# A change to a kernel

A Trainium2 kernel in raw Bass. Each change is traced through the code before it is run; then its result is given, and at the end why.

## The inputs

From the reference program:

~~~python
D_MODEL = 1024
BATCH = 1
SEQ = 512
DEPTH = 1
HEAD_DIM = 64
SCALE = HEAD_DIM ** -0.5
EPS = 1e-6
NEG = -1e30
DIL_PAIRS = ((128, 1), (512, 4), (2048, 16))
N_DIL_GROUPS = len(DIL_PAIRS)
HEADS_A = 8
WIDTH_A = N_DIL_GROUPS * HEADS_A * HEAD_DIM
OUT_A = HEADS_A * HEAD_DIM
ROT_DIM_A = HEAD_DIM // 4
THETA_PARTIAL = 500000.0
HEADS_B_Q = 8
HEADS_B_KV = 2
WIDTH_B_Q = HEADS_B_Q * HEAD_DIM
WIDTH_B_KV = HEADS_B_KV * HEAD_DIM
OUT_B = WIDTH_B_Q
Q_BLOCK = 128
GRID_W = 64
THETA_AXIAL = 10000.0
N_BRANCHES = 2
IN_COLS = 3 * WIDTH_A + WIDTH_B_Q + 2 * WIDTH_B_KV + N_BRANCHES * D_MODEL
N_EXPERTS = 32
TOP_K = 4
D_FF = 1024
SWIGLU_LIMIT = 7.0
SWIGLU_ALPHA = 1.702
EXPERT_BLOCK = 128
DEPTH_2 = 2
CHUNK = 64
NEG_INF = -1e30
N_BRANCH = 3
BR_WIDTH = 512
SGU_BLOCK = 128
SGU_GROUPS = 8
SGU_GROUP_DIM = BR_WIDTH // SGU_GROUPS
MLA_HEADS = 8
MLA_NOPE = 64
MLA_ROPE = 32
MLA_V = 64
MLA_QK = MLA_NOPE + MLA_ROPE
MLA_Q_RANK = 256
MLA_KV_RANK = 128
ROPE_BASE = 10000.0
def setup_inputs(seed=0):
    out = dict(first_inputs(seed))
    for name, value in second_inputs(seed + 1).items():
        if name != "x":
            out[name + "_2"] = value
    return out
def setup_inputs(seed=0):
    import zlib
    import numpy as np
    out = dict(_drawn_inputs(seed))
    spreads = {}
    factors = {'b_gate': 6.055,
     'kn_a': 4.745,
     'qn_b': 3.036,
     'b_gate_up': 3.193,
     'b_down': 3.562,
     'sgu_ln_b_2': 5.314,
     'mla_q_norm_g_2': 5.081,
     'mla_kv_norm_g_2': 3.425}
    for name, (base, spread) in spreads.items():
        noise = np.random.default_rng([zlib.crc32(name.encode()), seed]).standard_normal(out[name].shape)
        drawn = base * np.exp(spread * noise) if base else spread * noise
        out[name] = __import__('jax').numpy.asarray(drawn.astype(out[name].dtype))
    for name, factor in factors.items():
        out[name] = (out[name] * factor).astype(out[name].dtype)
    return out
~~~

## The kernel

This version passes the check below. Parts that the changes do not touch are left out, as marked.

~~~python
from contextlib import ExitStack
import numpy as np
import concourse.bass as bass
from concourse import mybir
P = 128
S = 512
TT = S // P
D = 1024
E = 64
EPS = 1e-6
NEG = -1e30
ATT_SCALE = E ** -0.5
DILATIONS = ((128, 1), (512, 4), (2048, 16))
GRID_W = 64
NE, TOPK = 32, 4
LIMIT, ALPHA = 7.0, 1.702
MAXBLK = S * TOPK // P + NE
MLA_SCALE = 96 ** -0.5
F32 = mybir.dt.float32
BF16 = mybir.dt.bfloat16
I32 = mybir.dt.int32
# ... lines 22 to 35 left out
WIDE = S + 2 * P
def window_masks():
# ... lines 38 to 40 left out
    cols = []
# ... lines 42 to 65 left out
class At(dict):
    def of(self, name):
        return self.get(name, 0)
    def step(self, by, times=1):
        for k, v in by.items():
            self[k] = self.of(k) + times * v
    def inside(self, i, by):
        c = At(self)
        for k, v in by.items():
            c[k] = self.of(k) + i * v
        return c
def build(nc, A, out):
    ctx = ExitStack()
    with ctx:
# ... lines 80 to 85 left out
        X, HT, W, CON = 0, 4096, 8192, 12288
# ... lines 87 to 92 left out
        GAINS = off
        off += 512
        MASKA = off
# ... lines 96 to 99 left out
        SC = off
        PTS = SC + 3072
        QST = PTS + 1536
        SM = QST + 1536
# ... lines 104 to 109 stand in the diff
            return AR[p0:p0 + p, o:o + a * b].rearrange("p (a b) -> p a b", a=a)
        def v3(o, a, b, c, p=P, p0=0):
            return AR[p0:p0 + p, o:o + a * b * c].rearrange("p (a b c) -> p a b c", a=a, b=b)
        def dyn(o, n, p=P, p0=0):
            return AR[p0:p0 + p, bass.ds(o, n)]
        ident = v(CO["ident"], P)
# ... lines 116 to 122 stand in the diff
                 "h2_out logit_mm top_rdy top_exp sel_rdy pos_mm addr_rdy list_in listed lists_in gathered gmat_rdy table_rdy "
                 "slot_in ch0 ch1 ch2 ch3 ch4 ch5 ch_free xt xt_free gu_rdy gu_out act_g sig_g act_rdy rows_out "
                 "y_rdy rsc_rdy tok_rdy scattered bdown_in comb0 comb1 comb2 comb3 fin_mm x_out "
                 "ws_in ws_rdy sgu_mm sgu_in ln_sd lat_ms lat_sd lat_rdy "
                 "bias_rows0 bias_rows1 seen post_ms post_sd "
# ... lines 128 to 134 stand in the diff
            return count + BASE
        def apart(eng, count):
            if not isinstance(count, int):
                eng.sem_inc(SEM["seen"])
        V, AC, G, PE = nc.vector, nc.scalar, nc.gpsimd, nc.tensor
        ENG = {"pe": PE, "act": AC, "dve": V, "pool": G}
        def fence(who, eng, c):
            ENG[who].drain().then_inc(SEM[who + "_done"], 1)
            for other in ("pe", "act", "dve", "pool"):
                if other != who:
                    eng.wait_ge(SEM[other + "_done"], c.of("fence") + 1)
                    apart(eng, c.of("fence") + 1)
            c["fence"] = c.of("fence") + 1
        def sp_after(sp, c):
            for other in ("pe", "act", "dve", "pool"):
# ... lines 150 to 157 stand in the diff
            def sp(self, sp, c):
                c["fence"] = c.of("fence") + 1
                if self.of_sp:
                    self.of_sp(sp, c)
                self.done(c)
            def pe(self, pe, c):
                fence("pe", pe, c)
                if self.of_pe:
                    self.of_pe(pe, c)
                self.done(c)
            def act(self, act, c):
                fence("act", act, c)
                if self.of_act:
                    self.of_act(act, c)
                self.done(c)
            def dve(self, dve, c):
                fence("dve", dve, c)
                if self.of_dve:
                    self.of_dve(dve, c)
                self.done(c)
            def pool(self, pool, c):
                fence("pool", pool, c)
                if self.of_pool:
                    self.of_pool(pool, c)
                self.done(c)
        def tr_pe(pe, c, k, ins):
            n = c.of("tr") + k
            pe.wait_ge(SEM["tr_free"], up(n - 3))
# ... lines 186 to 191 left out
            last.then_inc(SEM["tr"], 1)
        def tr_out(eng, who, c, k, dst, cnt, m=P):
# ... lines 194 to 201 left out
                V.tensor_copy(dst, src).then_inc(SEM["tr_free"], 1)
        def dense_sp(sp, c, k, src):
            T = c.of("T") + k
            for h in range(2):
                for dst, s_ in [src(h)]:
                    if h == 0:
                        sp.wait_ge(SEM["w0_free"], up(T))
                        apart(sp, T)
                    else:
                        sp.wait_ge(SEM["mm"], up(4 * T))
                        apart(sp, 4 * T)
                    sp.dma_start(dst, s_).then_inc(SEM["w0_in" if h == 0 else "w1_in"], 16)
        def dense_pe(pe, c, k, lhsT, kt, ncols, before=None, moving=None):
            T = c.of("T") + k
            for h in range(2):
                pe.wait_ge(SEM["w0_in" if h == 0 else "w1_in"], 16 * T + 16)
                apart(pe, 16 * T + 16)
                for tt in range(TT):
                    if h == 0:
                        pe.wait_ge(SEM["ev"], up(4 * T + tt - 3))
# ... lines 222 to 243 left out
        def rows(ap2d, kt, h, c0, ncols):
            src = ap2d.rearrange("(k p) n -> p k n", p=P)[:, h * (kt // 2):(h + 1) * (kt // 2), bass.ds(c0, ncols)]
# ... lines 246 to 264 stand in the diff
                    if tt + 1 < TT:
                        square(tt + 1)
                    act.wait_ge(SEM["norm_ms"], up(c.of("norm_ms") + tt + 1))
                    apart(act, c.of("norm_ms") + tt + 1)
                    AC.activation(sd[:, tt:tt + 1], ss[:, tt:tt + 1], ACT.Sqrt).then_inc(SEM["norm_sd"], 1)
# ... lines 270 to 273 left out
            def dve_(dve, c):
                def mean(tt):
                    dve.wait_ge(SEM["norm_sq"], up(c.of("norm_sq") + tt + 1))
                    apart(dve, c.of("norm_sq") + tt + 1)
                    m = ss[:, tt:tt + 1]
                    V.tensor_scalar(m, m, 1.0 / D, EPS, ALU.mult, ALU.add).then_inc(SEM["norm_ms"], 1)
                dve.wait_ge(SEM["grow_in"], 16 * c.of("grow") + 16)
                apart(dve, 16 * c.of("grow") + 16)
                mean(0)
                for tt in range(TT):
                    if tt + 1 < TT:
                        mean(tt + 1)
                    dve.wait_ge(SEM["norm_sd"], up(c.of("norm_sd") + tt + 1))
                    apart(dve, c.of("norm_sd") + tt + 1)
                    V.reciprocal(sd[:, tt:tt + 1], sd[:, tt:tt + 1])
                    V.drain()
# ... lines 290 to 302 stand in the diff
            w = nb * 2 * half
            cu = v(QST, nh * w).rearrange("p (h b) -> p h b", h=nh)
# ... lines 305 to 320 left out
        def qk_tile(k, cfg, prev):
            nh = cfg["nh"]
            def pe_(pe, c):
# ... lines 324 to 329 left out
            def act_(act, c):
# ... lines 331 to 344 left out
            def dve_(dve, c):
# ... lines 346 to 359 left out
                    V.tensor_tensor(st, st, cfg["gain"](c, k).unsqueeze(1).to_broadcast([P, nh, E]), ALU.mult)
# ... lines 361 to 368 left out
        w_in = A["w_in"]
# ... lines 370 to 379 left out
                "gain": lambda c, k: dyn(GAINS + (c.of("tile") + k) * E, E)}
# ... lines 381 to 383 left out
        cfgKB = {"nh": 2, "ncols": 256, "rope": RB, "cnt": 1,
# ... lines 385 to 387 left out
                 "gain": lambda c, k: v(GAINS + 7 * E, E)}
# ... lines 389 to 407 stand in the diff
                    qb[who](eng, c)
                    kb[who](eng, c)
                    if who == "pe":
                        for tt in range(TT):
                            eng.wait_ge(SEM["qk_ready"], up(c.of("qk_ready") + 28 + tt + 1))
                            apart(eng, c.of("qk_ready") + 28 + tt + 1)
                            tr_pe(eng, c, 28 + tt, cfgKB["ins"](tt))
                    if who == "act":
# ... lines 416 to 428 stand in the diff
            def v_pe(pe, c):
# ... lines 430 to 438 left out
            def v_dve(dve, c):
                dve.wait_ge(SEM["mask_in"], 32)
            return heads, Stage({"T": 3}, sp=v_sp, pe=v_pe, act=v_act, dve=v_dve)
        def attention(a):
            wide = a.get("wide")
            units = 4 * TT
            room = WIDE if wide else S
            tiles_of = [a["W"](i) // P for i in range(TT)]
            groups_of = [-(-2 * nt // 4) for nt in tiles_of]
            first_group = [sum(groups_of[x % TT] for x in range(u)) for u in range(units + 1)]
            KC = {"u": units, "g": first_group[units], "pairs": 4, "biased": 4 if a.get("sp") else 0}
# ... lines 450 to 456 stand in the diff
                return v(SM + 128 + 8 * o + 2 * (u % 4) + s, n)
            def pe_(pe, c):
                def scores(u):
                    p, i = u // TT, u % TT
                    pe.wait_ge(SEM["sm"], up(c.of("u") + (u if wide else u - 1)))
# ... lines 462 to 467 left out
                def turn(u):
# ... lines 469 to 497 left out
            def act_(act, c):
# ... lines 499 to 519 left out
            def dve_(dve, c):
                def top(u):
# ... lines 522 to 533 left out
                    V.tensor_scalar(stat(0, u, 0, 2), stat(2, u, 0, 2), -a["scale"], None, ALU.mult).then_inc(SEM["sm"], 1)
# ... lines 535 to 543 left out
                def finish(p):
                    dve.wait_ge(SEM["pv"], up(c.of("u") + TT * (p + 1)))
                    a["finish"](p, PS[:, 6 + p % 2]).then_inc(SEM["o_done"], 1)
# ... lines 547 to 558 left out
        def attention_first():
            maskb = v(MASKA, MW // 2).bitcast(BF16)
            def scores(p, s, i):
# ... lines 562 to 565 left out
                return [(q_of(0), k_of(0, 0, S), 0, S), (q_of(1), k_of(1, i * P, P), S, P),
                        (q_of(2), k_of(2, i * P, P), S + P, P)]
# ... lines 568 to 577 stand in the diff
                                 "mask": lambda p, s, i: v(CO["zeros"], S)})
            return dilated, grouped
        def transpose_stage(items, residues=False):
# ... lines 581 to 593 left out
            def pe_(pe, c):
                for k, tt, q, src, dst in units():
                    tr_pe(pe, c, k, [src[:, tt, (4 * q + a) * P:(4 * q + a + 1) * P] for a in range(4)])
            def dve_(dve, c):
                for k, tt, q, src, dst in units():
                    if k % 2 == 1:
                        dve.wait_ge(SEM["tr_free"], up(c.of("tr") + k))
                        apart(dve, c.of("tr") + k)
                        tr_out(dve, "dve", c, k, place(dst, q, tt), 4)
            def act2(act, c):
                for k, tt, q, src, dst in units():
                    if k % 2 == 0:
                        act.wait_ge(SEM["tr_free"], up(c.of("tr") + k))
# ... lines 607 to 609 left out
        def merge_stage(B, nbr, yT, w_branch, w_gate, gate_bias, gb_at):
            merged = v2(B + 4096 + (2048 if nbr == 3 else 0), TT, D)
            base = B + 4096 + (2048 if nbr == 3 else 0)
# ... lines 613 to 625 stand in the diff
                    c = c0.inside(n, KC)
                    for b in range(nbr):
                        dense_pe(pe, c, 2 * b, lambda kk, tt: yT[b][:, kk, tt * P:(tt + 1) * P], 4, 512)
                        dense_pe(pe, c, 2 * b + 1, lambda kk, tt: hT[:, kk, tt * P:(tt + 1) * P], 8, 512)
            def act_(act, c0):
                for n in range(0, 2):
                    c = c0.inside(n, KC)
                    for b in range(nbr):
                        for tt in range(TT):
                            act.wait_ge(SEM["mm"], up(unit(c, 2 * b, tt)))
                            apart(act, unit(c, 2 * b, tt))
                            act.wait_ge(SEM["applied"], up(c.of("sig") + (4 * b + tt - 3 if b else 0)))
                            apart(act, c.of("sig") + (4 * b + tt - 3 if b else 0))
                            AC.activation(v(PJ + 512 * tt, 512), PS[:, tt], ACT.Copy).then_inc(SEM["ev"], 1)
                        for tt in range(TT):
                            act.wait_ge(SEM["sig_in"], up(c.of("sig") + 4 * b + tt + 1))
# ... lines 642 to 644 left out
            def dve_(dve, c0):
                V.memset(v(base, 4096), 0.0)
                V.drain()
                dve.wait_ge(SEM["gb_in"], 16 * c0.of("gb") + 16)
                apart(dve, 16 * c0.of("gb") + 16)
                for n in range(0, 2):
                    c = c0.inside(n, KC)
                    for b in range(nbr):
# ... lines 653 to 658 left out
                        def apply(tt):
                            dve.wait_ge(SEM["sig_out"], up(c.of("sig") + 4 * b + tt + 1))
# ... lines 661 to 668 left out
                        for tt in range(TT):
                            logits(tt)
                            if tt:
# ... lines 672 to 690 stand in the diff
                    for tt in range(TT):
                        dve.wait_ge(SEM["mm"], up(unit(c, 0, tt)))
# ... lines 693 to 702 stand in the diff
        def router_stage():
            lg, mx, ix, e4, idxf = (v2(R, TT, NE), v2(R + 128, TT, 8), v2(R + 160, TT, 8),
# ... lines 705 to 709 left out
            Gm = v2(R + 1536, TT, NE)
            addrf = v(R + 1664, 16)
# ... lines 712 to 719 stand in the diff
                sp.dma_start(v(BT, 512), A["b_gate_up_T"]).then_inc(SEM["slot_in"], 16)
                sp.wait_ge(SEM["slot_in"], 64)
                sp.dma_start(LIST.rearrange("(p n) o -> p (n o)", p=P), sent).then_inc(SEM["list_in"], 16)
            def pe_(pe, c):
                pe.wait_ge(SEM["slot_in"], 64)
# ... lines 725 to 741 left out
            def act_(act, c):
# ... lines 743 to 746 left out
            def dve_(dve, c):
                dve.wait_ge(SEM["slot_in"], 64)
# ... lines 749 to 839 left out
            def pool_(pool, c):
                pool.wait_ge(SEM["addr_rdy"], up(1))
                pool.wait_ge(SEM["list_in"], 16)
                for a_ in range(16):
# ... lines 844 to 850 stand in the diff
        ch = [v2(BIG + 4096 * q, 8, 512) for q in range(4)] + [v2(BIG + 4096 * q, 4, D) for q in (4, 5)]
        def expert_stage():
# ... lines 853 to 860 left out
            HB = P // 2
            def nblocks(eng):
                return eng.value_load(v(NBLK, 1, 1).bitcast(I32), min_val=1, max_val=MAXBLK)
            def entry(eng, at, j, hi):
                return eng.value_load(AR[0:1, bass.ds(j + at, 1)].bitcast(I32), min_val=0, max_val=hi)
# ... lines 866 to 871 stand in the diff
                nb = nblocks(sp)
                with sp.Fori(0, nb) as j:
                    e = entry(sp, BE, j, NE - 1)
                    for q in range(6):
                        sp.wait_ge(SEM["ch_free"], up(6 * j + q + 1))
                        apart(sp, 6 * j + q + 1)
                        sp.dma_start(v(BIG + 4096 * q, 4096), A["w_experts"][bass.ds(e, 1), q].rearrange("o p n -> p (o n)")).then_inc(SEM[f"ch{q}"], 16)
            def pe_(pe, c):
# ... lines 880 to 883 left out
                def gather_T(n, free=0):
                    pe.wait_ge(SEM["gathered"], 16 * n)
# ... lines 886 to 952 left out
            def act_(act, c):
# ... lines 954 to 988 left out
            def dve_(dve, c):
# ... lines 990 to 996 left out
                with dve.Fori(0, nb) as j:
# ... lines 998 to 1005 left out
                    for h in range(2):
                        g, u, s_ = v2(GS_, 4, P), v2(US_, 4, P), v2(SG_, 4, P)
# ... lines 1008 to 1027 left out
            def pool_(pool, c):
# ... lines 1029 to 1068 left out
        def combine_stage():
            BD = W
            def sp_(sp, c):
                sp_after(sp, c)
                sp.dma_start(v(BD, D, NE), A["b_down"]).then_inc(SEM["bdown_in"], 16)
                for tt in range(TT):
                    sp.dma_start(v(BIG + 4096 * tt, 4096),
                                 YD[tt * 512:(tt + 1) * 512, :].rearrange("(p k) d -> p (k d)", k=4)).then_inc(
                                     SEM[f"comb{tt}"], 16)
            def pe_(pe, c):
# ... lines 1079 to 1084 left out
            def dve_(dve, c):
# ... lines 1086 to 1096 left out
        def output_stage():
            def sp_(sp, c):
                sp_after(sp, c)
                sp.dma_start(out.rearrange("b (u r) d -> u (b r) d", r=4), x3).then_inc(SEM["x_out"], 16)
                sp.wait_ge(SEM["x_out"], 16)
            return Stage({}, sp=sp_)
        YA, YB, YC = BIG, BIG + 2048, BIG + 4096
        def wl(name):
# ... lines 1105 to 1125 stand in the diff
                sp0(sp, c)
            def pe_(pe, c):
# ... lines 1128 to 1134 left out
            def act_(act, c):
# ... lines 1136 to 1156 left out
            def dve_(dve, c):
# ... lines 1158 to 1192 left out
                                    v(SM + 32 + 2 * q, 2).unsqueeze(2).to_broadcast([P, 2, 256]), ALU.add)
                V.drain()
# ... lines 1195 to 1204 stand in the diff
                sp_after(sp, c)
                sp.dma_start(v(LROW, 384), A["mla_norms"][bass.ds(c.of("layer"), 1)].rearrange("o w -> (o w)").partition_broadcast(P)).then_inc(
                    SEM["bdown_in"], 16)
                sp0(sp, c)
            def act_(act, c):
# ... lines 1210 to 1224 left out
                for tt in range(TT):
                    act.wait_ge(SEM["tr"], up(c.of("tr") + tt + 1))
# ... lines 1227 to 1229 left out
                    AC.activation(v(CKVT + tt * P, P), PS[:, 4 + tt, 256:384], ACT.Copy).then_inc(SEM["tr_free"], 1)
            def dve_(dve, c):
# ... lines 1232 to 1258 left out
            def pe_(pe, c):
                pe0(pe, c)
                for tt in range(TT):
# ... lines 1262 to 1268 stand in the diff
                    dense_sp(sp, c, n, lambda h: rows(uq(c), 2, h, n * 384, 384))
                for n in range(2):
# ... lines 1271 to 1298 left out
            raised = Stage({"T": 4}, sp=sp2, pe=pe2, act=act2, dve=dve2)
            def heads():
# ... lines 1301 to 1309 left out
            def copy3(who, par):
                def run(eng, c):
                    for k, tt, hq, src, dst in heads():
                        if k % 2 == par:
                            eng.wait_ge(SEM["tr_free"], up(c.of("tr") + k))
# ... lines 1315 to 1317 left out
            turned = Stage({"tr": 16}, pe=pe3, act=copy3("act", 0), dve=copy3("dve", 1))
            def W_(i):
                return P * (i + 1)
# ... lines 1321 to 1328 stand in the diff
                "mask": lambda p, s, i: v(CO["chunk_mask"] + S - W_(i), W_(i))})
# ... lines 1330 to 1339 stand in the diff
                    for tt in range(TT):
                        act.wait_ge(SEM["mm"], up(unit(c, k, tt)))
# ... lines 1342 to 1347 left out
                            AC.activation(v(YC + 512 * tt, 512), PS[:, tt], ACT.Sigmoid).then_inc(SEM["ev"], 1)
            def dve_(dve, c):
# ... lines 1350 to 1356 stand in the diff
                return v(SC + 5120 + 256 * s, 256)
            def bias_at(p, s):
                return SC + 3072 + 1024 * (p % 2) + 512 * s
            def biases(pool, c0):
                for p in range(4):
                    if p > 1:
                        pool.wait_ge(SEM["sm"], up(c0.of("u") + 4 * (p - 1)))
                    for s in range(2):
                        pool.wait_ge(SEM[f"bias_rows{s}"], 16 * (c0.of("biased") + p) + 16)
# ... lines 1366 to 1372 left out
            def rows_of(sp, c0):
                sp_after(sp, c0)
                for p in range(4):
                    if p:
                        sp.wait_ge(SEM["biased"], up(c0.of("biased") + p))
                    for s in range(2):
                        src = A["rel_rows"][c0.of("layer") * 8 + 2 * p + s]
                        sp.dma_start(raw(s), src).then_inc(SEM[f"bias_rows{s}"], 16)
# ... lines 1381 to 1401 stand in the diff
                    for tt in range(TT):
# ... lines 1403 to 1407 left out
                        if n == 1:
                            act.wait_ge(SEM["post_ms"], up(c.of("post_ms") + tt + 1))
# ... lines 1410 to 1417 stand in the diff
                    apart(dve, unit(c, 1, tt))
                    V.tensor_tensor(s_, sq[:, tt:tt + 1], sq[:, 4 + tt:5 + tt], ALU.add)
                    V.drain()
                    V.tensor_scalar(s_, s_, 1.0 / D, EPS, ALU.mult, ALU.add).then_inc(SEM["post_ms"], 1)
                    dve.wait_ge(SEM["post_sd"], up(c.of("post_sd") + tt + 1))
# ... lines 1423 to 1434 stand in the diff
            BIG, 2, [v2(OA, 4, S), v2(OB, 4, S)], lambda c, b: A["w_proj_a"] if b == 0 else A["w_proj_b"],
            (lambda c: w_in, 5376), lambda c: A["b_gate"], BIG + 16384)
        out_1 = out_stage(mT, lambda c: A["w_out"])
        norm_ffn = norm_stage(lambda c: A["norm_ffn_g"], BIG, want_h2=True)
        route = router_stage()
        experts = expert_stage()
        combine = combine_stage()
        norm_pre = norm_stage(lambda c: A["pre_g_2"][bass.ds(c.of("layer"), 1)].rearrange("o w -> (o w)"), LB, natural=True)
        gating = sgu_stage()
        latents, raised, turn_latent, latent_attention = latent_stages()
        heads_2, chunk_attention = chunk_stages()
        YT = [v2(LB, 4, S), v2(YB, 4, S), v2(YC, 4, S)]
        turn_2 = transpose_stage([(v2(YA, TT, 512), YT[0], 4)])
        merge_2, turn_merged_2, mT2 = merge_stage(
            LB, 3, YT, lambda c, b: A["w_branch_2"][bass.ds(c.of("layer"), 1)].rearrange("o n c d -> (o n) c d")[b],
            (w2, 4512), lambda c: A["gate_b_2"][bass.ds(c.of("layer"), 1)].rearrange("o w -> (o w)"), SC)
        out_2 = out_post_stage(mT2, wl("w_out_2"), LB)
# ... lines 1452 to 1460 left out
        def _(sp):
            c = At()
            load.sp(sp, c)
# ... lines 1464 to 1472 stand in the diff
            route.sp(sp, c)
            experts.sp(sp, c)
            combine.sp(sp, c)
# ... lines 1476 to 1490 stand in the diff
            output.sp(sp, c)
# ... lines 1492 to 1649 left out
def kernel(**inputs):
# ... lines 1651 to 1654 left out
    A = {k: nc.dram_tensor(f"in_{k}", a.shape, mybir.dt.from_np(a.dtype), kind="ExternalInput").ap() for k, a in m.items()}
# ... lines 1656 to 1659 left out
~~~

## The check

Each version is built for the chip and then run in the instruction-level simulator with its race detector on. The run must end, and the outputs must be finite and agree with the reference within bounds. A version can fail by a data race, a semaphore race, a deadlock, NaN or inf, wrong values, a read of memory that it has not written, or a refusal by the build. The simulator fills memory that was never written with NaN and refuses most reads of bytes that still belong to an earlier tile. The race detector takes semaphore waits and drains, with what follows from them, as order. Queue order serves between TensorE's matmuls and transposes, except in the row-tile case below; on another engine it does not order a compute instruction's write after an earlier compute instruction's read, whatever the distance. It also counts as data races, when nothing orders them, two engines on one PSUM bank and 32-partition quadrant, reads included; two matmuls from different row tiles of one tiling mode into one bank and quadrant; and two Pool instructions in which different Q7 cores both read or both write the same 16 partitions, the cores being counted from each operand's start partition. A wait on an engine's compute instruction covers its earlier compute instructions. Most reads of SBUF or PSUM bytes last written under another tensor's name are refused, padding included.

## Change 1, to the kernel above

~~~diff
--- before.py
+++ after.py
@@ -104,6 +104,7 @@
         GROW = SM + 1024
         BIG = GROW + 1536
         LB = BIG + 6144
+        POST = MASKA
         def v(o, n, p=P, p0=0):
             return AR[p0:p0 + p, o:o + n]
         def v2(o, a, b, p=P, p0=0):
@@ -116,7 +117,7 @@
         x3 = v2(X, TT, D)
         hT = v2(HT, 8, S)
         Wh = [v2(W, 4, 512), v2(W + 2048, 4, 512)]
-        names = ("const_in mask_in grow_in norm_sq norm_ms norm_sd norm_h tr tr_free "
+        names = ("x0_in x1_in x2_in x3_in post_in gains_in const_in mask_in grow_in norm_sq norm_ms norm_sd norm_h tr tr_free "
                  "w0_in w1_in w0_free mm ev qk_ms qk_sd qk_ready "
                  "biased qk sm p_rdy normed pt_rdy pt_free pv o_done "
                  "gb_in sig_in sig_out applied "
@@ -128,7 +129,7 @@
                  "pe_done act_done dve_done pool_done").split()
         SEM = {n: ctx.enter_context(nc.semaphore(n)) for n in names}
         BASE = 16
-        FROM_ZERO = set("const_in mask_in grow_in w0_in w1_in h2_out gb_in list_in listed lists_in gathered slot_in ch0 ch1 ch2 "
+        FROM_ZERO = set("x0_in x1_in x2_in x3_in post_in gains_in const_in mask_in grow_in w0_in w1_in h2_out gb_in list_in listed lists_in gathered slot_in ch0 ch1 ch2 "
                         "ch3 ch4 ch5 scattered bdown_in comb0 comb1 comb2 comb3 x_out ws_in bias_rows0 "
                         "bias_rows1 seen pe_done act_done dve_done pool_done".split())
         def up(count):
@@ -150,8 +151,9 @@
                 sp.wait_ge(SEM[other + "_done"], c.of("fence"))
                 apart(sp, c.of("fence"))
         class Stage:
-            def __init__(self, counts, sp=None, pe=None, act=None, dve=None, pool=None):
+            def __init__(self, counts, sp=None, pe=None, act=None, dve=None, pool=None, lead=None):
                 self.counts = counts
+                self.lead = lead
                 self.of_sp, self.of_pe, self.of_act, self.of_dve, self.of_pool = sp, pe, act, dve, pool
             def done(self, c):
                 c.step(self.counts)
@@ -246,19 +248,19 @@
             return Wh[h][:, 0:kt // 2, 0:ncols], src
         def in_order(dst, tt):
             return dst.rearrange("p a (u r) -> p a r u", r=4)[:, :, tt]
-        def norm_stage(gain, HB, want_h2=False, natural=False):
+        def norm_stage(gain, HB, want_h2=False, natural=False, first=False):
             ss = v(SM, 4)
             sd = v(SM + 4, 4)
             hb = v2(HB, TT, D)
             def sp_(sp, c):
-                sp_after(sp, c)
-                sp.dma_start(v(GROW, D), gain(c).partition_broadcast(P)).then_inc(SEM["grow_in"], 16)
                 if want_h2:
                     sp.wait_ge(SEM["norm_h"], up(c.of("norm_h") + 4))
                     apart(sp, c.of("norm_h") + 4)
                     sp.dma_start(H2D.rearrange("(t p) d -> p t d", p=P), hb).then_inc(SEM["h2_out"], 16)
             def act_(act, c):
                 def square(tt):
+                    if first:
+                        act.wait_ge(SEM[f"x{tt}_in"], 16)
                     AC.activation(hb[:, tt], x3[:, tt], ACT.Square, accum_out=ss[:, tt:tt + 1]).then_inc(SEM["norm_sq"], 1)
                 square(0)
                 for tt in range(TT):
@@ -290,13 +292,17 @@
                     V.scalar_tensor_tensor(hb[:, tt], x3[:, tt], sd[:, tt:tt + 1], v(GROW, D),
                                            ALU.mult, ALU.mult).then_inc(SEM["norm_h"], 1)
             def pe_(pe, c):
+                if first:
+                    pe.wait_ge(SEM["const_in"], 16)
                 for tt in range(TT):
                     pe.wait_ge(SEM["norm_h"], up(c.of("norm_h") + tt + 1))
                     apart(pe, c.of("norm_h") + tt + 1)
                     for q in range(2):
                         tr_pe(pe, c, 2 * tt + q, [hb[:, tt, (4 * q + a) * P:(4 * q + a + 1) * P] for a in range(4)])
+            def lead(sp, c):
+                sp.dma_start(v(GROW, D), gain(c).partition_broadcast(P)).then_inc(SEM["grow_in"], 16)
             return Stage({"norm_sq": 4, "norm_ms": 4, "norm_sd": 4, "norm_h": 4, "grow": 1, "tr": 8},
-                  sp=sp_, act=act_, dve=dve_, pe=pe_)
+                  sp=sp_, act=act_, dve=dve_, pe=pe_, lead=lead)
         ST = [v(SC + 512 * tt, 512) for tt in range(TT)]
         SQ = [v(PTS + 512 * (tt % 2), 512) for tt in range(TT)]
         def rotate(dst, src, tc, ts, nh, nb, half, paired=False):
@@ -389,19 +395,23 @@
         QKC = {"tr": 4, "T": 1, "qk_ms": 4, "qk_sd": 4, "qk_ready": 4, "tile": 1}
         def constants():
             def sp_(sp, c):
-                sp.dma_start(x3, A["x"].rearrange("b (t p) d -> p (b t) d", p=P)).then_inc(SEM["const_in"], 16)
+                for tt in range(TT):
+                    sp.dma_start(x3[:, tt], A["x"][0, tt * P:(tt + 1) * P]).then_inc(SEM[f"x{tt}_in"], 16)
+                norm_mix.lead(sp, c)
                 sp.dma_start(v(CON, NCONST), A["consts"]).then_inc(SEM["const_in"], 16)
-                sp.dma_start(v(GAINS, 512), A["qk_gains"].partition_broadcast(P)).then_inc(SEM["const_in"], 16)
+                heads_1.lead(sp, c)
+                sp.dma_start(v(GAINS, 512), A["qk_gains"].partition_broadcast(P)).then_inc(SEM["gains_in"], 16)
                 sp.dma_start(v(RVAL, 16).bitcast(I32), A["assignment"]).then_inc(SEM["mask_in"], 16)
                 sp.dma_start(v(MASKA, MW // 2).bitcast(BF16), A["masks"]).then_inc(SEM["mask_in"], 16)
-            def any_(eng, c):
-                eng.wait_ge(SEM["const_in"], 48)
-            return Stage({}, sp=sp_, pe=any_, act=any_, dve=any_, pool=any_)
+            return Stage({}, sp=sp_)
         def project_first():
             first, inner = qk_tile(0, cfgA, None), qk_tile(0, cfgA, cfgA)
             qb, kb = qk_tile(6, cfgQB, cfgA), qk_tile(7, cfgKB, cfgQB)
             def qk_program(who):
                 def run(eng, c):
+                    if who == "dve":
+                        eng.wait_ge(SEM["const_in"], 16)
+                        eng.wait_ge(SEM["gains_in"], 16)
                     first[who](eng, c)
                     for i in range(1, 6):
                         inner[who](eng, c.inside(i, QKC))
@@ -416,13 +426,15 @@
                         for tt in range(TT):
                             tr_out(eng, "act", c, 28 + tt, cfgKB["dst"](c, 7, tt), 1)
                 return run
+            def lead(sp, c):
+                dense_sp(sp, c, 0, lambda h: rows(w_in, 8, h, 0, 512))
             def sp_(sp, c):
-                for i in range(0, 6):
+                for i in range(1, 6):
                     dense_sp(sp, c.inside(i, QKC), 0, lambda h: rows(w_in, 8, h, i * 512, 512))
                 dense_sp(sp, c, 6, lambda h: rows(w_in, 8, h, 4608, 512))
                 dense_sp(sp, c, 7, lambda h: rows(w_in, 8, h, 5120, 256))
             heads = Stage({k: 8 * n for k, n in QKC.items()}, sp=sp_, pe=qk_program("pe"), act=qk_program("act"),
-                  dve=qk_program("dve"))
+                  dve=qk_program("dve"), lead=lead)
             def v_sp(sp, c):
                 for i in range(0, 3):
                     dense_sp(sp, c.inside(i, {"T": 1}), 0, lambda h: rows(w_in, 8, h, i * 512 + 3072, 512))
@@ -450,7 +462,7 @@
             def prob(u, s):
                 return SC + room * (2 * (u % 3) + s)
             def turn_at(u):
-                return W + 2 * room * (u % 2)
+                return a["turn"][u % 2]
             def score_bank(u, s):
                 return 2 * s if wide else 2 * (u % 2) + s
             def stat(o, u, s, n=1):
@@ -568,10 +580,10 @@
             def value(p, s, i, q):
                 g, tile = (0, q) if q < TT else (q - TT + 1, i)
                 return v(VA + tile * 1536 + g * 512 + p * P + s * E, E)
-            dilated = attention({"wide": True, "scale": ATT_SCALE, "W": lambda i: WIDE, "scores": scores, "value": value,
+            dilated = attention({"turn": (QST, BIG + 25600), "wide": True, "scale": ATT_SCALE, "W": lambda i: WIDE, "scores": scores, "value": value,
                                  "finish": lambda p, ps: V.tensor_copy(v(OA + p * 512, S), ps),
                                  "mask": lambda p, s, i: maskb[:, i * WIDE:(i + 1) * WIDE]})
-            grouped = attention({"scale": ATT_SCALE, "W": lambda i: S,
+            grouped = attention({"turn": (PTS, PTS + 1024), "scale": ATT_SCALE, "W": lambda i: S,
                                  "scores": lambda p, s, i: [(v(QBT + p * 512 + i * P, P, E, E * s), v(KBT, S, E, E * s), 0, S)],
                                  "value": lambda p, s, i, q: v(VB + q * P + s * E, E),
                                  "finish": lambda p, ps: V.tensor_copy(v(OB + p * 512, S), ps),
@@ -613,13 +625,16 @@
             PJ = base + 8192
             GS = PJ + 2048
             KC = {"T": 2 * nbr, "sig": 4 * nbr}
+            def lead(sp, c0):
+                dense_sp(sp, c0, 0, lambda h: rows(w_branch(c0, 0), 4, h, 0, 512))
             def sp_(sp, c0):
                 sp_after(sp, c0)
                 sp.dma_start(v(gb_at, nbr * D), gate_bias(c0).partition_broadcast(P)).then_inc(SEM["gb_in"], 16)
                 for n in range(0, 2):
                     c = c0.inside(n, KC)
                     for b in range(nbr):
-                        dense_sp(sp, c, 2 * b, lambda h: rows(w_branch(c0, b), 4, h, n * 512, 512))
+                        if n + b:
+                            dense_sp(sp, c, 2 * b, lambda h: rows(w_branch(c0, b), 4, h, n * 512, 512))
                         dense_sp(sp, c, 2 * b + 1, lambda h: rows(w_gate[0](c0), 8, h, n * 512 + w_gate[1] + b * D, 512))
             def pe_(pe, c0):
                 for n in range(0, 2):
@@ -672,19 +687,20 @@
                                 apply(tt - 1)
                         apply(TT - 1)
                         V.drain()
-            merge = Stage({"T": 4 * nbr, "sig": 8 * nbr, "gb": 1}, sp=sp_, pe=pe_, act=act_, dve=dve_)
+            merge = Stage({"T": 4 * nbr, "sig": 8 * nbr, "gb": 1}, sp=sp_, pe=pe_, act=act_, dve=dve_, lead=lead)
             turned = v2(base + 4096, 8, S)
             return merge, transpose_stage([(merged, turned, 8)], residues=nbr == 3), turned
         def out_products(mT, w_out):
+            def lead(sp, c0):
+                dense_sp(sp, c0, 0, lambda h: rows(w_out(c0), 8, h, 0, 512))
             def sp_(sp, c0):
-                for n in range(0, 2):
-                    dense_sp(sp, c0.inside(n, {"T": 1}), 0, lambda h: rows(w_out(c0), 8, h, n * 512, 512))
+                dense_sp(sp, c0, 1, lambda h: rows(w_out(c0), 8, h, 512, 512))
             def pe_(pe, c0):
                 for n in range(0, 2):
                     dense_pe(pe, c0.inside(n, {"T": 1}), 0, lambda kk, tt: mT[:, kk, tt * P:(tt + 1) * P], 8, 512)
-            return sp_, pe_
+            return lead, sp_, pe_
         def out_stage(mT, w_out):
-            sp_, pe_ = out_products(mT, w_out)
+            lead, sp_, pe_ = out_products(mT, w_out)
             def dve_(dve, c0):
                 for n in range(0, 2):
                     c = c0.inside(n, {"T": 1})
@@ -693,10 +709,10 @@
                         apart(dve, unit(c, 0, tt))
                         xs = dyn(X + tt * D + n * 512, 512)
                         V.tensor_tensor(xs, xs, PS[:, tt], ALU.add).then_inc(SEM["ev"], 1)
-            return Stage({"T": 2}, sp=sp_, pe=pe_, dve=dve_)
+            return Stage({"T": 2}, sp=sp_, pe=pe_, dve=dve_, lead=lead)
         R = SC
         GATES, GT, BT = R + 2560, R + 2624, R + 3200
-        WR = BIG + 8192
+        WR = R + 3712
         TAB = QST
         LISTS = TT * NE
         BE, BCOL, NBLK, FEW = SM + 64, SM + 128, SM + 192, SM + 256
@@ -712,8 +728,8 @@
             addr = v(R + 1696, 16).bitcast(I32)
             brow = v(R + 1728, NE)
             gates = v2(GATES, TT, 4)
-            sent = v(BIG + 12288, S * NE // P).bitcast(I32)
-            def sp_(sp, c):
+            sent = v(R + 3968, S * NE // P).bitcast(I32)
+            def lead(sp, c):
                 sp.dma_start(v2(WR, 8, NE), A["w_router"].rearrange("(k p) e -> p k e", p=P)).then_inc(SEM["slot_in"], 16)
                 sp.dma_start(brow, A["b_router"].partition_broadcast(P)).then_inc(SEM["slot_in"], 16)
                 sp.dma_start(sent, A["nobody"]).then_inc(SEM["slot_in"], 16)
@@ -844,7 +860,7 @@
                     G.indirect_dma_start(out=LIST, out_offset=bass.IndirectOffsetOnAxis(ap=addr.bitcast(U32)[:, a_:a_ + 1], axis=0),
                                          in_=v(RVAL, 16).bitcast(I32)[:, a_:a_ + 1], in_offset=None).then_inc(SEM["listed"], 16)
                 pool.wait_ge(SEM["listed"], 16 * 16)
-            return Stage({}, sp=sp_, pe=pe_, act=act_, dve=dve_, pool=pool_)
+            return Stage({}, pe=pe_, act=act_, dve=dve_, pool=pool_, lead=lead)
         XG, XT, AT_, Y_, GS_, US_, SG_ = HT, HT + 1024, HT + 2048, W, W + 1024, W + 1536, W + 2048
         GU_ = HT + 3072
         RSC, TOK, BCUR, ALLR, ALLT = W + 2561, W + 2562, W + 2564, W + 2592, W + 2592 + TT * NE
@@ -866,6 +882,7 @@
             def sp_(sp, c):
                 sp.wait_ge(SEM["listed"], 16 * 16)
                 sp_after(sp, c)
+                norm_pre.lead(sp, c)
                 sp.dma_start(lists.rearrange("p (b e) -> p b e", e=NE),
                              LIST.rearrange("(b p e) o -> p b (e o)", p=P, e=NE)).then_inc(SEM["lists_in"], 16)
                 sp.wait_ge(SEM["table_rdy"], up(1))
@@ -1105,21 +1122,28 @@
             return lambda c: A[name][bass.ds(c.of("layer"), 1)].rearrange("o a b -> (o a) b")
         w2 = wl("w_in_2")
         def dense_hT(k0, cols, across=()):
+            def lead(sp, c):
+                dense_sp(sp, c, k0, lambda h: rows(w2(c), 8, h, *cols[0]))
             def sp_(sp, c):
                 for k, (c0, n) in enumerate(cols):
-                    dense_sp(sp, c, k0 + k, lambda h: rows(w2(c), 8, h, c0, n))
+                    if k:
+                        dense_sp(sp, c, k0 + k, lambda h: rows(w2(c), 8, h, c0, n))
             def pe_(pe, c):
                 for k, (c0, n) in enumerate(cols):
                     dense_pe(pe, c, k0 + k, lambda kk, tt: hT[:, kk, tt * P:(tt + 1) * P], 8, n,
                              moving=(lambda kk: hT[:, kk]) if k in across else None)
-            return sp_, pe_
+            return lead, sp_, pe_
         def sgu_stage():
             U, Vv, Z, WS, SCR, ROW = (LB + o for o in (0, 2048, 4096, 6144, 7168, 9216))
-            sp0, pe0 = dense_hT(0, [(0, 512), (512, 512), (1024, 512)])
+            lead, sp0, pe0 = dense_hT(0, [(0, 512), (512, 512), (1024, 512)])
             st = v(SM, 16)
             def sp_(sp, c):
                 sp_after(sp, c)
                 l = c.of("layer")
+                sp.dma_start(v(POST, D), A["post_g_2"][bass.ds(l, 1)].rearrange("o w -> (o w)").partition_broadcast(P)).then_inc(
+                    SEM["post_in"], 16)
+                if l == 0:
+                    norm_pre.lead(sp, c.inside(1, {"layer": 1}))
                 sp.dma_start(v2(WS, 8, P), A["sgu_w_T"][bass.ds(l, 1)].rearrange("o s g t -> s (o g) t")).then_inc(SEM["ws_in"], 16)
                 sp.dma_start(v(ROW, 1024), A["sgu_ln"][bass.ds(l, 1)].rearrange("o w -> (o w)").partition_broadcast(P)).then_inc(SEM["ws_in"], 16)
                 sp.dma_start(v(SM + 32, 8), A["sgu_b_T"][bass.ds(l, 1)].rearrange("o t g -> t (o g)")).then_inc(SEM["ws_in"], 16)
@@ -1195,10 +1219,10 @@
                 for tt in range(TT):
                     ya = v(YA + 512 * tt, 512).rearrange("p (g c) -> p g c", g=8)
                     V.tensor_tensor(ya, ya, v3(SCR, 8, TT, E)[:, :, tt], ALU.mult)
-            return Stage({"T": 3}, sp=sp_, pe=pe_, act=act_, dve=dve_)
+            return Stage({"T": 3}, sp=sp_, pe=pe_, act=act_, dve=dve_, lead=lead)
         QM, KV, DN, CQT, CKVT, LROW, MQT, MKT = (LB + o for o in (0, 3072, 8192, 9856, 10880, 11392, 11776, 15872))
         def latent_stages():
-            sp0, pe0 = dense_hT(0, [(1536, 416), (1952, 512)], across=(1,))
+            lead, sp0, pe0 = dense_hT(0, [(1536, 416), (1952, 512)], across=(1,))
             st = v(SM, 8)
             dn = v2(DN, TT, 416)
             def sp_(sp, c):
@@ -1262,7 +1286,7 @@
                     pe.wait_ge(SEM["lat_rdy"], up(4 * c.of("layer") + tt + 1))
                     apart(pe, 4 * c.of("layer") + tt + 1)
                     tr_pe(pe, c, tt, [dn[:, tt, a * P:(a + 1) * P] for a in range(3)])
-            latents = Stage({"T": 2, "tr": 4}, sp=sp_, act=act_, dve=dve_, pe=pe_)
+            latents = Stage({"T": 2, "tr": 4}, sp=sp_, act=act_, dve=dve_, pe=pe_, lead=lead)
             uq, ukv = wl("mla_w_uq_2"), wl("mla_w_ukv_2")
             def sp2(sp, c):
                 for n in range(2):
@@ -1321,8 +1345,7 @@
             def finish(p, ps):
                 o = v(YB + p * 512, S)
                 return V.tensor_tensor(o, ps, o, ALU.mult)
-            return latents, raised, turned, attention({
-                "scale": MLA_SCALE, "W": W_, "finish": finish,
+            return latents, raised, turned, attention({"turn": (PTS, PTS + 1024), "scale": MLA_SCALE, "W": W_, "finish": finish,
                 "scores": lambda p, s, i: [(v(MQT + s * 512 + p * 1024 + i * P, P, 96),
                                             v(MKT + s * 512 + p * 1024, W_(i), 96), 0, W_(i))],
                 "value": lambda p, s, i, q: v(KV + q * 1280 + p * 320 + s * 160 + 96, E),
@@ -1330,10 +1353,9 @@
         CQK, CV = LB, LB + 4096
         def chunk_stages():
             c0s = 1952 + 512
-            sp0, pe_ = dense_hT(0, [(c0s, 512), (c0s + 512, 512), (c0s + 1024, 512), (c0s + 1536, 512)],
+            lead, sp0, pe_ = dense_hT(0, [(c0s, 512), (c0s + 512, 512), (c0s + 1024, 512), (c0s + 1536, 512)],
                                 across=(0, 1, 3))
             def sp_(sp, c):
-                sp_after(sp, c)
                 sp0(sp, c)
             def act_(act, c):
                 for k in range(4):
@@ -1350,7 +1372,7 @@
                 dve.wait_ge(SEM["ev"], up(unit(c, 3, 3)))
                 apart(dve, unit(c, 3, 3))
                 V.tensor_tensor(v(YC, 2048), v(YC, 2048), v(SC, 2048), ALU.mult)
-            heads = Stage({"T": 4}, sp=sp_, pe=pe_, act=act_, dve=dve_)
+            heads = Stage({"T": 4}, sp=sp_, pe=pe_, act=act_, dve=dve_, lead=lead)
             def W_(i):
                 return P * (i + 1)
             def raw(s):
@@ -1381,21 +1403,17 @@
             def finish(p, ps):
                 o = v(YC + p * 512, S)
                 return V.tensor_tensor(o, ps, o, ALU.mult)
-            return heads, attention({
-                "scale": ATT_SCALE, "W": W_, "finish": finish, "pool": biases, "sp": rows_of,
+            return heads, attention({"turn": (LB + 6144, LB + 7168), "scale": ATT_SCALE, "W": W_, "finish": finish, "pool": biases, "sp": rows_of,
                 "scores": lambda p, s, i: [(v(CQK + p * 512 + i * P, P, E, E * s),
                                             v(CQK + 2048 + p * 512, W_(i), E, E * s), 0, W_(i))],
                 "value": lambda p, s, i, q: v(CV + q * 512 + p * P + s * E, E),
                 "mask": lambda p, s, i: v(bias_at(p, s) + S - W_(i), W_(i))})
         def out_post_stage(mT, w_out, YO):
-            products_sp, pe_ = out_products(mT, w_out)
+            lead, products_sp, pe_ = out_products(mT, w_out)
             st = v(SM, 4)
             sq = v(SM + 8, 8)
             yo = v2(YO, TT, D)
             def sp_(sp, c):
-                sp_after(sp, c)
-                sp.dma_start(v(GROW, D), A["post_g_2"][bass.ds(c.of("layer"), 1)].rearrange("o w -> (o w)").partition_broadcast(P)).then_inc(
-                    SEM["grow_in"], 16)
                 products_sp(sp, c)
             def act_(act, c):
                 for n in range(2):
@@ -1410,8 +1428,7 @@
                             apart(act, c.of("post_ms") + tt + 1)
                             AC.activation(st[:, tt:tt + 1], st[:, tt:tt + 1], ACT.Sqrt).then_inc(SEM["post_sd"], 1)
             def dve_(dve, c):
-                dve.wait_ge(SEM["grow_in"], 16 * c.of("grow") + 16)
-                apart(dve, 16 * c.of("grow") + 16)
+                dve.wait_ge(SEM["post_in"], 16 * c.of("layer") + 16)
                 for tt in range(TT):
                     s_ = st[:, tt:tt + 1]
                     dve.wait_ge(SEM["ev"], up(unit(c, 1, tt)))
@@ -1423,12 +1440,12 @@
                     apart(dve, c.of("post_sd") + tt + 1)
                     V.reciprocal(s_, s_)
                     V.drain()
-                    V.scalar_tensor_tensor(yo[:, tt], yo[:, tt], s_, v(GROW, D), ALU.mult, ALU.mult)
+                    V.scalar_tensor_tensor(yo[:, tt], yo[:, tt], s_, v(POST, D), ALU.mult, ALU.mult)
                     V.drain()
                     V.tensor_tensor(x3[:, tt], x3[:, tt], yo[:, tt], ALU.add)
-            return Stage({"T": 2, "grow": 1, "post_ms": 4, "post_sd": 4}, sp=sp_, pe=pe_, act=act_, dve=dve_)
+            return Stage({"T": 2, "post_ms": 4, "post_sd": 4}, sp=sp_, pe=pe_, act=act_, dve=dve_, lead=lead)
         load = constants()
-        norm_mix = norm_stage(lambda c: A["norm_mix_g"], BIG)
+        norm_mix = norm_stage(lambda c: A["norm_mix_g"], BIG, first=True)
         heads_1, values_1 = project_first()
         dilated, grouped = attention_first()
         merge_1, turn_merged_1, mT = merge_stage(
@@ -1464,9 +1481,13 @@
             norm_mix.sp(sp, c)
             heads_1.sp(sp, c)
             values_1.sp(sp, c)
+            merge_1.lead(sp, c)
             dilated.sp(sp, c)
             grouped.sp(sp, c)
             merge_1.sp(sp, c)
+            route.lead(sp, c)
+            norm_ffn.lead(sp, c)
+            out_1.lead(sp, c)
             turn_merged_1.sp(sp, c)
             out_1.sp(sp, c)
             norm_ffn.sp(sp, c)
@@ -1476,15 +1497,21 @@
             for layer in range(0, 2):
                 cl = c.inside(layer, per_layer)
                 norm_pre.sp(sp, cl)
+                sp_after(sp, cl)
+                gating.lead(sp, cl)
                 gating.sp(sp, cl)
+                latents.lead(sp, cl)
                 latents.sp(sp, cl)
                 raised.sp(sp, cl)
+                heads_2.lead(sp, cl)
                 turn_latent.sp(sp, cl)
                 latent_attention.sp(sp, cl)
                 heads_2.sp(sp, cl)
+                merge_2.lead(sp, cl)
                 chunk_attention.sp(sp, cl)
                 turn_2.sp(sp, cl)
                 merge_2.sp(sp, cl)
+                out_2.lead(sp, cl)
                 turn_merged_2.sp(sp, cl)
                 out_2.sp(sp, cl)
             c.step(per_layer, 2)
~~~

### Trace

1. Inventory in diff order.
- `POST = MASKA` names a 1024-word row.
- Six semaphores are added to `names` and `FROM_ZERO`.
- `Stage` takes `lead`.
- `norm_stage` loses its `sp_after`, its GROW load becomes `lead`, and `first` adds waits on x0..x3 and const_in.
- `constants` splits the x load, issues two leads, moves gains to gains_in, and drops the waits at 48.
- `project_first` loads tile 0 in `lead`, and dve waits for constants and gains.
- `turn_at` leaves W for QST, BIG+25600, PTS, and LB+6144.
- Merge, out, `dense_hT` and router get leads. WR and `sent` move to R+3712 and R+3968.
- The expert stage and sgu issue `norm_pre.lead`, and sgu loads POST.
- Chunk and out_post drop `sp_after`, and out_post waits on post_in.
- The SP program interleaves the leads.

2. Start-up. `act.wait_ge(SEM[f"x{tt}_in"], 16)` stands before each Square, and each semaphore has one increment. DVE reads `x3[:, tt]` only after norm_sd tt, which ACT raises after having waited for x tt. PE waits const_in 16 before the first transpose with `ident`, and const_in now has exactly one DMA. `A["x"][0, tt*P:(tt+1)*P]` into `x3[:, tt]` gives row tt*128+p to partition p, as the old rearrange did. Shapes are [128,1024] on both sides.

3. Who reads constants without the old wait at 48? DVE in `project_first` waits const_in and gains_in itself. ACT and Pool have no such wait. Both pass the fence into heads_1, which waits `pe_done`. PE's drain there follows its const_in wait in norm_mix, so const_in is ordered for them. Gains are read through `cfg["gain"]` in `V.tensor_tensor`, on DVE. ACT's lines in `qk_tile` are left out, but the printed gain read is DVE's.

4. First weights. `heads_1.lead` runs with T=0: waits w0_free at 16 and mm at 16, the BASE values. The initial raising of BASE is in left-out lines. The same two waits opened the old tile 0. The loop then runs i=1..5, then 6 and 7, so eight tiles go to w0_in and w1_in, and PE still waits 16*T+16 for T=0..7. Nothing is loaded twice.

5. Does `merge_1.lead` overwrite something in W? It comes after values_1, T=8+3=11. Half 0 waits w0_free up(11), half 1 waits mm up(44), all of the projection's matmuls. The attention stages then run with merge weights lying in W. Their only printed W use was `turn_at`, now `a["turn"][u % 2]`. `merge_1.sp` skips n=0,b=0 through `if n + b`, and its counter T is still 11, since attention steps no T.

6. Turn buffers. Dilated: room 768, size 1536. Probabilities end at SC+768*6=SC+4608=QST, and QST+1536=SM, so slot 0 fits exactly. Slot 1 is BIG+25600 to BIG+27136. Twelve 512-word tiles each for q and k, 6144 for VA, 2048+512+512 for the B operands and 4096 for OA and OB add to 25600, which suggests the slot starts right after them. The real offsets and the width of AR are left out, so that stays open.
Grouped: room 512, probabilities end SC+3072=PTS, slots PTS..+1024 and +1024..+2048, ending 1024 below SM. Latent is the same. Chunk: CV ends at LB+4096+2048=LB+6144, and the slots fill LB+6144..LB+8192. Its bias rows reach SC+5632. No overlap. Every attention is its own Stage with a fence before it.

7. `route.lead` after `merge_1.sp`: does it hit live SC? `merge_1.sp` opened with `sp_after`, which waits for all engines to have entered merge, so grouped attention is finished with SC. Merge_1 works in BIG+4096..BIG+18432. Turning, out_1 and norm_ffn name BIG, HT, X, SM, GROW and W. BT ends R+3712, WR takes 256 words to R+3968, `sent` 128 to R+4096, below TAB at R+4608. The four DMAs make 64, matching `slot_in` 64 everywhere. The list DMA follows SP's wait for 64. Router lines 749 to 839 are unseen; no other printed name of the router lies in that range.

8. GROW traffic. Increments: norm_mix to 16, ffn to 32, experts to 48, sgu at l==0 to 64. Waits are 16*grow+16. Grow runs 0, 1, 2, then 3, since out_post no longer counts one. That needs `per_layer` to come from the stages' counts; its definition is left out. Ordering: ffn's lead follows merge's `sp_after`, so norm_mix's reads are past. Experts' lead follows `sp_after` at expert entry, past norm_ffn. Sgu's follows `sp_after` at sgu entry, past layer 0's norm_pre. Each next increment is therefore also ordered after the previous dve wait. Gain index: layer 0 in experts, and `c.inside(1, {"layer": 1})` gives 1. Whether hidden expert lines use GROW as scratch cannot be seen.

9. POST. The masks are read in dilated attention only, so MASKA is dead in layers. Load at l=0 and l=1 follows `sp_after` at sgu entry; for l=1 that is after out_post of layer 0. DVE waits `16 * c.of("layer") + 16`, 16 then 32, on a from-zero semaphore. The increment to 32 cannot meet the wait at 16.

10. Removed `sp_after` in chunk and out_post. Both now issue only W loads, each guarded by w0_free and mm. `gating.lead` writes W after the added `sp_after(sp, cl)`, which uses norm_pre's fence count. That means combine, whose b_down sits in W, has ended. Good for layer 1 too: out_2 has ended.

11. Can SP block the others? `heads_2.lead` waits for raised matmuls whose weights are already issued. `merge_2.lead` waits for chunk projections, also issued, and precedes `rows_of`, which chunk attention needs later. `out_2.lead` and `out_1.lead` need merge's matmuls, whose last weights and bias row are issued. `latents.lead` needs sgu products; its ws_in loads came earlier. No cycle appears. `out_products` sends n=0 in lead and index 1 in sp, once each. `dense_hT` skips k=0 likewise.

12. Names: `norm_pre`, `norm_mix` and `heads_1` are used inside closures called only from the SP block, after their assignment in `build`. Every stage whose `.lead` is called passes one.

13. Weighing. All printed orders and counts close. The riskiest new access is merge weights in W during dilated attention, closed by `return a["turn"][u % 2]`. The remaining doubts are unseen: the arena's reach to BIG+27136, hidden scratch in GROW or R+3712, and `per_layer`. The forecast is a pass.

Verdict before the run: it passes the check (chance of passing: 82 in 100).

### Result

The version passed the check.

## Why change 1 passed

A near version failed with a semaphore race:

~~~text
SemaphoreRace: PE (I-572) waits for semaphore $105 const_in >= 16, which can be met by SP (I-57) (incremented it to 16) and also by SP (I-62) (incremented it to 32): on hardware the wait may pass after either.
~~~

From that version to this one (the hunks that bear on the fault; 4 others are left out):

~~~diff
--- before.py
+++ after.py
@@ -118,5 +118,5 @@
         hT = v2(HT, 8, S)
         Wh = [v2(W, 4, 512), v2(W + 2048, 4, 512)]
-        names = ("x0_in x1_in x2_in x3_in post_in const_in mask_in grow_in norm_sq norm_ms norm_sd norm_h tr tr_free "
+        names = ("x0_in x1_in x2_in x3_in post_in gains_in const_in mask_in grow_in norm_sq norm_ms norm_sd norm_h tr tr_free "
                  "w0_in w1_in w0_free mm ev qk_ms qk_sd qk_ready "
                  "biased qk sm p_rdy normed pt_rdy pt_free pv o_done "
@@ -130,5 +130,5 @@
         SEM = {n: ctx.enter_context(nc.semaphore(n)) for n in names}
         BASE = 16
-        FROM_ZERO = set("x0_in x1_in x2_in x3_in post_in const_in mask_in grow_in w0_in w1_in h2_out gb_in list_in listed lists_in gathered slot_in ch0 ch1 ch2 "
+        FROM_ZERO = set("x0_in x1_in x2_in x3_in post_in gains_in const_in mask_in grow_in w0_in w1_in h2_out gb_in list_in listed lists_in gathered slot_in ch0 ch1 ch2 "
                         "ch3 ch4 ch5 scattered bdown_in comb0 comb1 comb2 comb3 x_out ws_in bias_rows0 "
                         "bias_rows1 seen pe_done act_done dve_done pool_done".split())
@@ -401,5 +401,5 @@
                 sp.dma_start(v(CON, NCONST), A["consts"]).then_inc(SEM["const_in"], 16)
                 heads_1.lead(sp, c)
-                sp.dma_start(v(GAINS, 512), A["qk_gains"].partition_broadcast(P)).then_inc(SEM["const_in"], 16)
+                sp.dma_start(v(GAINS, 512), A["qk_gains"].partition_broadcast(P)).then_inc(SEM["gains_in"], 16)
                 sp.dma_start(v(RVAL, 16).bitcast(I32), A["assignment"]).then_inc(SEM["mask_in"], 16)
                 sp.dma_start(v(MASKA, MW // 2).bitcast(BF16), A["masks"]).then_inc(SEM["mask_in"], 16)
@@ -411,5 +411,6 @@
                 def run(eng, c):
                     if who == "dve":
-                        eng.wait_ge(SEM["const_in"], 32)
+                        eng.wait_ge(SEM["const_in"], 16)
+                        eng.wait_ge(SEM["gains_in"], 16)
                     first[who](eng, c)
                     for i in range(1, 6):
~~~

The easiest place to break was the start-up. PE no longer waits at 48 for `x`, the constants and the gains together. It takes `pe.wait_ge(SEM["const_in"], 16)` before its first transposes, while SP is still issuing loads.

In the near version both `A["consts"]` and `A["qk_gains"]` incremented `const_in`. The message shows the result: PE (I-572) waits for 16, SP (I-57) raises it to 16 and SP (I-62) to 32, and nothing orders I-62 after the wait or after I-57. I-57 is likely the constants load and I-62 the gains load; the message does not name the buffers.

The deciding line is the gains load with `.then_inc(SEM["gains_in"], 16)`. It leaves one DMA on `const_in`, so 16 can mean only that the constants have landed. DVE, which needs both, waits 16 on each semaphore. The old wait at 48 was sound because it was the full total of three DMAs.

The message says that on hardware the wait may pass after either increment. The DMA page of the Trainium skill gives the chip side: up to 16 engines each post their own +1, so two DMAs in flight on one semaphore can fill the count before the first has landed. By that page PE could have used an incomplete `ident` on a chip (not run).

The trace in hindsight. The forecast was right. Step 2 decided it: "const_in now has exactly one DMA", with 16 as its full count. Step 3 completed it by finding the waits of the other engines. The recount agrees: `grow_in` reaches 16, 32, 48 and 64, `slot_in` 64, T is 11 at the first merge, and `sent` ends at R+4096, below TAB at R+4608. Step 6 inferred the start of a free region from sizes, with the offsets left out; steps 7 and 8 rested on unseen router lines, unseen expert lines and the missing definition of `per_layer`. The pass settles these doubts for the check: the arena reached far enough, no hidden scratch use clashed, and the counts agreed. It settles nothing about a chip.

To carry over. When one wait for all start-up loads is split into earlier, smaller waits, check that each semaphore waited on below its final total has no later DMA increment that is ordered neither after the wait nor after the increments the wait counts, and give each separately awaited load without such an order its own semaphore.
